# A change to a kernel

A Trainium2 kernel in raw Bass. Each change is traced through the code before it is run; then its result is given, and at the end why.

## The inputs

From the reference program:

~~~python
D_MODEL = 1024
BATCH = 1
SEQ = 256
DEPTH = 1
HEAD_DIM = 64
N_HEADS = D_MODEL // HEAD_DIM
N_HEADS_MOBA = N_HEADS // 2
N_HEADS_DIL = N_HEADS - N_HEADS_MOBA
MOBA_BLOCK = 256
MOBA_TOPK = 3
Q_BLOCK = 128
DILATED_BRANCHES = ((128, 1), (512, 4), (2048, 16))
D_FF = ((8 * D_MODEL // 3 + 255) // 256) * 256
ROPE_THETA = 10000.0
RMS_EPS = 1e-6
NEG_INF = -1e30
ATTN_SCALE = 1.0 / math.sqrt(HEAD_DIM)
kernel_name = "hybrid_moba_dilated_parallel_heads"
_drawn_inputs = setup_inputs
def setup_inputs(seed: int = 0) -> dict:
    key = jax.random.key(seed)
    ks = jax.random.split(key, 12)
    f32 = jnp.float32
    x = jax.random.normal(ks[0], (BATCH, SEQ, D_MODEL), f32)
    attn_norm = 1.0 + 0.02 * jax.random.normal(ks[1], (D_MODEL,), f32)
    w_in = jax.random.normal(ks[2], (D_MODEL, 3 * D_MODEL), f32) * D_MODEL ** -0.5
    moba_out_norm = 1.0 + 0.02 * jax.random.normal(ks[3], (N_HEADS_MOBA * HEAD_DIM,), f32)
    dil_out_norm = 1.0 + 0.02 * jax.random.normal(ks[4], (N_HEADS_DIL * HEAD_DIM,), f32)
    w_out = jax.random.normal(ks[5], (D_MODEL, D_MODEL), f32) * D_MODEL ** -0.5
    ffn_norm = 1.0 + 0.02 * jax.random.normal(ks[6], (D_MODEL,), f32)
    w_gate = jax.random.normal(ks[7], (D_MODEL, D_FF), f32) * D_MODEL ** -0.5
    w_up = jax.random.normal(ks[8], (D_MODEL, D_FF), f32) * D_MODEL ** -0.5
    w_down = jax.random.normal(ks[9], (D_FF, D_MODEL), f32) * D_FF ** -0.5
    final_norm = 1.0 + 0.02 * jax.random.normal(ks[10], (D_MODEL,), f32)
    return {"x": x, "attn_norm": attn_norm, "w_in": w_in,
            "moba_out_norm": moba_out_norm, "dil_out_norm": dil_out_norm,
            "w_out": w_out, "ffn_norm": ffn_norm, "w_gate": w_gate,
            "w_up": w_up, "w_down": w_down, "final_norm": final_norm}
def setup_inputs(seed=0):
    import zlib
    import numpy as np
    out = dict(_drawn_inputs(seed))
    spreads = {}
    factors = {'moba_out_norm': 5.565, 'dil_out_norm': 5.325, 'ffn_norm': 4.907, 'final_norm': 2.935}
    for name, (base, spread) in spreads.items():
        noise = np.random.default_rng([zlib.crc32(name.encode()), seed]).standard_normal(out[name].shape)
        drawn = base * np.exp(spread * noise) if base else spread * noise
        out[name] = __import__('jax').numpy.asarray(drawn.astype(out[name].dtype))
    for name, factor in factors.items():
        out[name] = (out[name] * factor).astype(out[name].dtype)
    return out
~~~

## The kernel

This version passes the check below.

~~~python
import concourse.bass as bass
from concourse import mybir
from contextlib import ExitStack
SEQ, D_MODEL, HEAD_DIM, D_FF = 256, 1024, 64, 2816
EPS = 1e-6
P = 128
SH = SEQ // P
KT = D_MODEL // P
NB = 512
GW = D_MODEL // 2
GH = GW // HEAD_DIM
HPAIRS = GH // 2
RING = 12
QUAD = 4
NQ = RING // QUAD
FC = 256
NCH = D_FF // FC
FT = FC // P
QKV_BLOCKS = 6 * KT
OUT_BLOCKS = KT * D_MODEL // NB
GU_BLOCKS = KT
DOWN_BLOCKS = FT * D_MODEL // NB
STEP_BLOCKS = GU_BLOCKS + DOWN_BLOCKS
FFN0 = QKV_BLOCKS + OUT_BLOCKS
STEP1 = FFN0 + GU_BLOCKS
LAG_HI, LAG_LO = 2, 4
BLOCKS = FFN0 + NCH * STEP_BLOCKS
PAIRS = BLOCKS // 2
HI0, LO0 = (STEP1 + RING - LAG_HI) // 2, (STEP1 + RING - LAG_LO) // 2
SC_TILES = 6
C_ID, C_COS, C_SIN, C_MASK = 0, P, P + SH * HEAD_DIM, P + 2 * SH * HEAD_DIM
MASK_W = P + SEQ
C_END = C_MASK + 2 * MASK_W
G_ATTN, G_MIX, G_FFN, G_END = 0, KT, 2 * KT, 3 * KT
PLAN = {
    7: [("take", 0)],
    12: [("turn", 0, 0, 0)],
    14: [("turn", 0, 0, 1)],
    15: [("take", 1)],
    20: [("turn", 0, 1, 0)],
    21: [("turn", 0, 1, 1)],
    22: [("score", 0, 0)],
    23: [("take", 2)],
    24: [("score", 0, 1)],
    25: [("probs", 0, 0)],
    26: [("probs", 0, 1), ("values", 0, 0)],
    27: [("values", 0, 1), ("score", 0, 2)],
    28: [("probs", 0, 2)],
    29: [("probs", 0, 3), ("values", 0, 2)],
    30: [("values", 0, 3)],
    31: [("probs", 0, 4), ("take", 3)],
    32: [("probs", 0, 5), ("values", 0, 4)],
    33: [("values", 0, 5)],
    34: [("oturn", 0, 0)],
    36: [("turn", 1, 0, 0)],
    37: [("turn", 1, 0, 1)],
    39: [("take", 4), ("oturn", 0, 1)],
    42: [("turn", 1, 1, 0)],
    44: [("turn", 1, 1, 1)],
    45: [("score", 1, 0)],
    47: [("score", 1, 1), ("take", 5)],
    48: [("probs", 1, 0)],
    49: [("probs", 1, 1), ("values", 1, 0)],
    50: [("values", 1, 1), ("score", 1, 2), ("probs", 1, 2)],
    51: [("probs", 1, 3), ("values", 1, 2), ("residual", 0)],
    52: [("values", 1, 3), ("oturn", 1, 0)],
    53: [("probs", 1, 4)],
    54: [("probs", 1, 5), ("values", 1, 4)],
    55: [("values", 1, 5), ("residual", 1), ("oturn", 1, 1)],
    59: [("residual", 2)],
    61: [("ffnturn", 0)],
    62: [("ffnturn", 1)],
    63: [("residual", 3)],
}
STEPS = [(i, item) for i in range(FFN0) for item in PLAN.get(i, [])]
TURNS = [item for _, item in STEPS if item[0] in ("turn", "probs", "oturn")]
BANK6 = {item: n for n, item in enumerate(TURNS)}
def attention_tile(u_tile):
    u, r = u_tile // 2, u_tile % 2
    if u == 0:
        return 0, [2 * i + r for i in range(4)], P
    return 1, [4 * (u - 1) + 2 * i + r for i in range(2)], SEQ
def build(nc, x, x_turned, weights, gains, final_norm, table, out):
    f32, f32r, bf16 = mybir.dt.float32, mybir.dt.float32r, mybir.dt.bfloat16
    ALU, ACT = mybir.AluOpType, mybir.ActivationFunctionType
    ctx = ExitStack()
    with ctx:
        def sb(name, shape, dt=f32):
            return ctx.enter_context(nc.sbuf_tensor(name, shape, dt))
        def sem(name):
            return ctx.enter_context(nc.semaphore(name))
        raw = sb("raw", [P, RING, NB])
        w_hi = sb("w_hi", [P, RING, NB], f32r)
        w_lo = sb("w_lo", [P, RING, NB], f32r)
        xs = sb("xs", [P, SH, D_MODEL])
        tab = sb("tab", [P, C_END])
        gain = sb("gain", [P, G_END])
        xT = sb("xT", [P, KT, SEQ])
        gain_out = sb("gain_out", [P, D_MODEL])
        scaled = sb("scaled", [P, 2, NB])
        x_hi = sb("x_hi", [P, KT, SEQ], f32r)
        x_lo = sb("x_lo", [P, KT, SEQ], f32r)
        o_hi = sb("o_hi", [P, KT, SEQ], f32r)
        o_lo = sb("o_lo", [P, KT, SEQ], f32r)
        qk = sb("qk", [P, 2, SH, GW])
        rot = sb("rot", [P, 2, SH, GW])
        rope_a = sb("rope_a", [P, GW])
        rope_b = sb("rope_b", [P, GW])
        vals = sb("vals", [P, 2, SH, GW])
        qkT = sb("qkT", [P, 2, 2, HPAIRS, SEQ])
        probs = sb("probs", [P, 4, NB])
        probsT = sb("probsT", [P, 2, NB])
        o_sb = sb("o_sb", [P, 2, SH, GW])
        neg_max = sb("neg_max", [P, 2, SH, GH])
        sums = sb("sums", [P, 2, SH, GH])
        rsums = sb("rsums", [P, 2, SH, GH])
        junk = sb("junk", [P, D_MODEL], bf16)
        silu = sb("silu", [P, SH, FC])
        hid = sb("hid", [P, SH, FC])
        h_hi = sb("h_hi", [P, FT * SH, P], f32r)
        h_lo = sb("h_lo", [P, FT * SH, P], f32r)
        ssq = sb("ssq", [P, 10])
        ssq2 = sb("ssq2", [P, 10])
        msq = sb("msq", [P, 10])
        rstd = sb("rstd", [P, 10])
        neg_half = sb("neg_half", [P, 10])
        bank = [ctx.enter_context(nc.psum_tensor(f"bank{i}", [P, NB], f32)) for i in range(8)]
        hidden = (h_hi[:].rearrange("p a s -> p (a s)"), h_lo[:].rearrange("p a s -> p (a s)"))
        hidden_last = (o_hi[:, 0:FT, :].rearrange("p a s -> p (a s)"), o_lo[:, 0:FT, :].rearrange("p a s -> p (a s)"))
        ident = tab[:, C_ID:C_ID + P]
        raw_full = [sem(f"raw_full{i}") for i in range(NQ)]
        in_x = [sem(f"in_x{s}") for s in range(SH)]
        in_xT = [sem(f"in_xT{j}") for j in range(KT // 2)]
        raw_first = sem("raw_first")
        in_gain = sem("in_gain")
        in_ident = sem("in_ident")
        in_tab = sem("in_tab")
        in_gout = sem("in_gout")
        hi_ready = sem("hi_ready")
        lo_ready = sem("lo_ready")
        blk_done = sem("blk_done")
        xt_pe = sem("xt_pe")
        xt_gained = sem("xt_gained")
        xt_hi = sem("xt_hi")
        xt_lo = sem("xt_lo")
        taken = sem("taken")
        rope_mul = sem("rope_mul")
        rotated = sem("rotated")
        b6_full = sem("b6_full")
        b6_free = sem("b6_free")
        scored = sem("scored")
        max_ready = sem("max_ready")
        exp_done = sem("exp_done")
        valued = sem("valued")
        rsum_ready = sem("rsum_ready")
        o_ready = sem("o_ready")
        ot_hi = sem("ot_hi")
        ot_lo = sem("ot_lo")
        sq_done = sem("sq_done")
        consts_ready = sem("consts_ready")
        msq_step = sem("msq_step")
        rstd_ready = sem("rstd_ready")
        res_done = sem("res_done")
        silu_done = sem("silu_done")
        hid_ready = sem("hid_ready")
        ht_pe = sem("ht_pe")
        ht_hi = sem("ht_hi")
        ht_lo = sem("ht_lo")
        fin_ready = sem("fin_ready")
        out_sent = sem("out_sent")
        RSTD_ORDER = ["attn", "o00", "o01", "o10", "o11", "ffn", "final"]
        rstd_count = {n: i + 1 for i, n in enumerate(RSTD_ORDER)}
        block = ctx.enter_context(nc.Block())
        @block.sync
        def _(sp):
            def load_xT(j):
                sp.dma_start(xT[:, 2 * j:2 * j + 2, :], x_turned[:, 2 * j:2 * j + 2, :]).then_inc(in_xT[j], 16)
            def quad(q, pos):
                sp.dma_start(raw[:, pos * QUAD:(pos + 1) * QUAD, :].rearrange("p b n -> p (b n)"),
                             weights[bass.ds(q, 1), :, :].rearrange("q p n -> (q p) n")).then_inc(raw_full[pos], 16)
            load_xT(0)
            sp.dma_start(raw[:, 0:2, :].rearrange("p b n -> p (b n)"), weights[0, :, 0:2 * NB]).then_inc(raw_first, 16)
            load_xT(1)
            sp.dma_start(raw[:, 2:4, :].rearrange("p b n -> p (b n)"),
                         weights[0, :, 2 * NB:4 * NB]).then_inc(raw_full[0], 16)
            load_xT(2)
            quad(1, 1)
            load_xT(3)
            quad(2, 2)
            for s in range(SH):
                sp.dma_start(xs[:, s, :], x[0, s * P:(s + 1) * P, :]).then_inc(in_x[s], 16)
            with sp.Fori(1, BLOCKS // RING) as r:
                for pos in range(NQ):
                    sp.wait_ge(lo_ready, r * (RING // 2) + (2 * pos + 2 - RING // 2))
                    quad(r * NQ + pos, pos)
            for q in range(BLOCKS // RING * NQ, BLOCKS // QUAD):
                sp.wait_ge(lo_ready, 2 * q - 4)
                quad(q, q % NQ)
            for s in range(SH):
                for n in range(2):
                    sp.wait_ge(fin_ready, 2 * s + n + 1)
                    sp.dma_start(out[0, s * P:(s + 1) * P, n * NB:(n + 1) * NB],
                                 xs[:, s, n * NB:(n + 1) * NB]).then_inc(out_sent, 16)
            sp.wait_ge(out_sent, 16 * 2 * SH)
        @block.tensor
        def _(pe):
            def three_pass(dst, a_hi, a_lo, slot, first, last):
                w1, w2 = w_hi[:, slot, :], w_lo[:, slot, :]
                pe.matmul(dst, a_hi, w1, start=first, stop=False)
                pe.matmul(dst, a_hi, w2, start=False, stop=False)
                return pe.matmul(dst, a_lo, w1, start=False, stop=last)
            def x_turn(j):
                dst = bank[4 + j]
                for a in range(2):
                    for s in range(SH):
                        kt = 2 * j + a
                        ins = pe.transpose(dst[:, a * SEQ + s * P:a * SEQ + (s + 1) * P],
                                           xs[:, s, kt * P:(kt + 1) * P], ident)
                ins.then_inc(xt_pe, 1)
            def item(it):
                kind = it[0]
                if kind == "turn":
                    _, g, qk_i, s = it
                    if it == TURNS[0]:
                        pe.wait_ge(in_ident, 16)
                    pe.wait_ge(rotated, g * 4 + qk_i * 2 + s + 1)
                    if BANK6[it]:
                        pe.wait_ge(b6_free, BANK6[it])
                    for p in range(HPAIRS):
                        ins = pe.transpose(bank[6][:, p * P:(p + 1) * P], rot[:, qk_i, s, p * P:(p + 1) * P], ident)
                    ins.then_inc(b6_full, 1)
                elif kind == "score":
                    _, g, u = it
                    pe.wait_ge(b6_free, BANK6[("turn", g, 1, 1)] + 1)
                    done = (g * 3 + u) * 2
                    if done:
                        pe.wait_ge(max_ready, done)
                    half, _, keys = attention_tile(2 * u)
                    for i in range(NB // keys):
                        for r in range(2):
                            head = attention_tile(2 * u + r)[1][i]
                            rows = slice(64 * r, 64 * r + 64)
                            ins = pe.matmul(bank[4 + r][:, i * keys:(i + 1) * keys],
                                            qkT[rows, g, 0, head // 2, half * P:(half + 1) * P],
                                            qkT[rows, g, 1, head // 2, 0:keys], start=True, stop=True)
                    ins.then_inc(scored, 1)
                elif kind == "probs":
                    _, g, t = it
                    T = g * SC_TILES + t
                    pe.wait_ge(exp_done, T + 1)
                    pe.wait_ge(b6_free, BANK6[it])
                    for i in range(NB // P):
                        ins = pe.transpose(bank[6][:, i * P:(i + 1) * P], probs[:, T % 4, i * P:(i + 1) * P], ident)
                    ins.then_inc(b6_full, 1)
                elif kind == "values":
                    _, g, t = it
                    T = g * SC_TILES + t
                    half, heads, keys = attention_tile(t)
                    pe.wait_ge(b6_free, BANK6[("probs", g, t)] + 1)
                    if t == 0:
                        pe.wait_ge(taken, 2 * (3 * g + 2) + 2)
                    if t in (0, 2) and T:
                        pe.wait_ge(o_ready, g * 2 + half)
                    kb = keys // P
                    for i, head in enumerate(heads):
                        for b in range(kb):
                            at = (i * kb + b) * P
                            ins = pe.matmul(bank[7][:, head * HEAD_DIM:(head + 1) * HEAD_DIM],
                                            probsT[:, T % 2, at:at + P],
                                            vals[:, g, b, head * HEAD_DIM:(head + 1) * HEAD_DIM],
                                            start=(b == 0), stop=(b == kb - 1))
                    ins.then_inc(valued, 1)
                elif kind == "oturn":
                    _, g, s = it
                    pe.wait_ge(o_ready, g * 2 + s + 1)
                    pe.wait_ge(b6_free, BANK6[it])
                    for k in range(KT // 2):
                        ins = pe.transpose(bank[6][:, k * P:(k + 1) * P], o_sb[:, g, s, k * P:(k + 1) * P], ident)
                    ins.then_inc(b6_full, 1)
                elif kind == "ffnturn":
                    n = it[1]
                    pe.wait_ge(res_done, 6 + 2 * (n // 2))
                    if n == 2:
                        pe.wait_ge(b6_free, len(TURNS))
                    x_turn(n)
            def qkv_block(i):
                j, k = i // KT, i % KT
                if k % 2 == 0:
                    pe.wait_ge(lo_ready, i // 2 + 1)
                if j == 0:
                    pe.wait_ge(xt_lo, k + 1)
                if j >= 2 and k == 0:
                    pe.wait_ge(taken, 2 * (j - 2) + 2)
                for s in range(SH):
                    cols = slice(s * P, (s + 1) * P)
                    ins = three_pass(bank[2 * (j % 2) + s][:], x_hi[:, k, cols], x_lo[:, k, cols], i % RING,
                                     k == 0, k == KT - 1)
                ins.then_inc(blk_done, 1)
            def out_block(i, s):
                t = i - QKV_BLOCKS
                g, n, kk = t // 8, t // 4 % 2, t % 4
                if s == 0 and kk % 2 == 0:
                    pe.wait_ge(lo_ready, i // 2 + 1)
                if n == 0 and kk == 0:
                    pe.wait_ge(ot_lo, 2 * g + s + 1)
                if kk == 0:
                    if g == 0:
                        pe.wait_ge(taken, 8 + 2 * n + s + 1)
                    else:
                        pe.wait_ge(res_done, 2 * n + s + 1)
                k, cols = g * 4 + kk, slice(s * P, (s + 1) * P)
                ins = three_pass(bank[2 * n + s][:], o_hi[:, k, cols], o_lo[:, k, cols], i % RING, kk == 0, kk == 3)
                if s == SH - 1:
                    ins.then_inc(blk_done, 1)
            for i in range(QKV_BLOCKS):
                qkv_block(i)
                for it in PLAN.get(i, []):
                    item(it)
            for i in range(QKV_BLOCKS, QKV_BLOCKS + OUT_BLOCKS // 2):
                for s in range(SH):
                    out_block(i, s)
                for it in PLAN.get(i, []):
                    item(it)
            for i in range(QKV_BLOCKS + OUT_BLOCKS // 2, FFN0, QUAD):
                for s in range(SH):
                    for b in range(QUAD):
                        out_block(i + b, s)
                        if s == SH - 1:
                            for it in PLAN.get(i + b, []):
                                item(it)
            def gate_up(pair0, k, slot, first_chunk):
                if k % 2 == 0:
                    pe.wait_ge(lo_ready, pair0 + (k // 2 + 1))
                    if first_chunk:
                        pe.wait_ge(xt_lo, KT + k // 2 + 1)
                for s in range(SH):
                    cols = slice(s * P, (s + 1) * P)
                    ins = three_pass(bank[4 + s][:], x_hi[:, k, cols], x_lo[:, k, cols], slot, k == 0, k == KT - 1)
                ins.then_inc(blk_done, 1)
            def turn_hidden(c, c_is_zero):
                pe.wait_ge(hid_ready, c * 2 + 2)
                if c_is_zero:
                    pe.wait_ge(xt_gained, 4)
                else:
                    pe.wait_ge(ht_lo, c)
                for t in range(FT):
                    for s in range(SH):
                        ins = pe.transpose(bank[6][:, (t * SH + s) * P:(t * SH + s + 1) * P],
                                           hid[:, s, t * P:(t + 1) * P], ident)
                ins.then_inc(ht_pe, 1)
            def down(c, pair0, slot0, first, last):
                for t in range(FT):
                    pe.wait_ge(lo_ready, pair0 + (t + 1))
                    if t == 0:
                        pe.wait_ge(ht_lo, c + 1)
                    for n in range(2):
                        for s in range(SH):
                            ins = three_pass(bank[2 * n + s][:], h_hi[:, t * SH + s, :], h_lo[:, t * SH + s, :],
                                             slot0 + 2 * t + n, first and t == 0, False)
                        ins.then_inc(blk_done, 1)
                    if last and t == 0:
                        turn_hidden(NCH - 1, False)
            def step(c, first=False, last=False):
                pair0 = c * (STEP_BLOCKS // 2) + (STEP1 - STEP_BLOCKS) // 2
                pe.wait_ge(hid_ready, c * 2)
                for k in range(KT):
                    gate_up(pair0, k, k, False)
                    if k == 1:
                        turn_hidden(c - 1, first)
                down(c - 1, pair0 + GU_BLOCKS // 2, GU_BLOCKS, first, last)
            pe.wait_ge(xt_gained, 2)
            for k in range(KT):
                gate_up(FFN0 // 2, k, (FFN0 + k) % RING, True)
                if k == 1:
                    item(("ffnturn", 2))
                    item(("ffnturn", 3))
            pe.wait_ge(res_done, 8)
            step(1, first=True)
            with pe.Fori(2, NCH - 1) as c:
                step(c)
            step(NCH - 1, last=True)
            pe.wait_ge(lo_ready, PAIRS)
            pe.wait_ge(ht_lo, NCH)
            for s in range(SH):
                for n in range(2):
                    for t in range(FT):
                        cols = slice((t * SH + s) * P, (t * SH + s + 1) * P)
                        ins = three_pass(bank[2 * n + s][:], hidden_last[0][:, cols], hidden_last[1][:, cols],
                                         2 * t + n, False, t == FT - 1)
                    ins.then_inc(blk_done, 1)
        @block.scalar
        def _(act):
            act.dma_start(gain[:], gains[:, :]).then_inc(in_gain, 16)
            act.dma_start(tab[:, 0:P], table[:, 0:P]).then_inc(in_ident, 16)
            act.dma_start(tab[:, P:C_END], table[:, P:C_END]).then_inc(in_tab, 16)
            def split_hi(slot, pos, quad_round, done):
                if quad_round is not None:
                    act.wait_ge(raw_full[pos], quad_round)
                if done is not None:
                    act.wait_ge(blk_done, done)
                act.activation(w_hi[:, slot:slot + 2, :], raw[:, slot:slot + 2, :], ACT.Copy).then_inc(hi_ready, 1)
            def split_pair(p):
                q = p // 2
                if p == 0:
                    act.wait_ge(raw_first, 16)
                split_hi(2 * p % RING, q % NQ, 16 * (q // NQ + 1) if p else None,
                         2 * p - 10 if p >= RING // 2 else None)
            def xt_upper(n):
                act.wait_ge(xt_gained, n + 1)
                act.activation(x_hi[:, 2 * n:2 * n + 2, :].rearrange("p k s -> p (k s)"),
                               scaled[:, n % 2, :], ACT.Copy).then_inc(xt_hi, 1)
            squared = [0]
            def sum_squares(src, width, dst):
                if squared[0]:
                    act.wait_ge(sq_done, squared[0])
                squared[0] += 1
                act.activation(junk[:, 0:width], src, ACT.Square, accum_out=dst).then_inc(sq_done, 1)
            act.wait_ge(in_gain, 16)
            for n in range(KT // 2):
                act.wait_ge(in_xT[n], 16)
                for k in (2 * n, 2 * n + 1):
                    act.activation(x_hi[:, k, :], xT[:, k, :], ACT.Copy,
                                   scale=gain[:, G_ATTN + k:G_ATTN + k + 1]).then_inc(xt_hi, 1)
                split_pair(n)
            for p in range(KT // 2, (RING - LAG_HI) // 2):
                split_pair(p)
            for s in range(SH):
                act.wait_ge(in_x[s], 16)
                sum_squares(xs[:, s, :], D_MODEL, ssq[:, s:s + 1])
            def residual_squares(n):
                for s in range(SH):
                    act.wait_ge(res_done, 4 + 2 * n + s + 1)
                    sum_squares(xs[:, s, n * NB:(n + 1) * NB], NB, (ssq2 if n else ssq)[:, 6 + s:7 + s])
            def item(it):
                kind = it[0]
                if kind == "take":
                    j = it[1]
                    g, w = j // 3, j % 3
                    act.wait_ge(blk_done, j * KT + KT)
                    act.wait_ge(rstd_ready, rstd_count["attn"])
                    for s in range(SH):
                        if w < 2:
                            if g:
                                act.wait_ge(rotated, w * 2 + s + 1)
                            dst = qk[:, w, s, :]
                        else:
                            dst = vals[:, g, s, :]
                        act.activation(dst, bank[2 * (j % 2) + s][:], ACT.Copy,
                                       scale=rstd[:, s:s + 1]).then_inc(taken, 1)
                elif kind == "turn":
                    _, g, qk_i, s = it
                    act.wait_ge(b6_full, BANK6[it] + 1)
                    act.activation(qkT[:, g, qk_i, :, s * P:(s + 1) * P],
                                   bank[6][:].rearrange("p (h s) -> p h s", h=HPAIRS), ACT.Copy,
                                   scale=1.0 if qk_i else HEAD_DIM ** -0.5).then_inc(b6_free, 1)
                elif kind == "score":
                    _, g, u = it
                    for t in (2 * u, 2 * u + 1):
                        half, heads, keys = attention_tile(t)
                        T = g * SC_TILES + t
                        act.wait_ge(max_ready, T + 1)
                        for i, head in enumerate(heads):
                            piece = probs[:, T % 4, i * keys:(i + 1) * keys]
                            ins = act.activation(piece, piece, ACT.Exp, bias=neg_max[:, g, half, head:head + 1],
                                                 scale=-1.0, accum_out=sums[:, g, half, head:head + 1])
                        ins.then_inc(exp_done, 1)
                elif kind == "oturn":
                    _, g, s = it
                    n = g * 2 + s
                    sum_squares(o_sb[:, g, s, :], GW, ssq[:, 2 + n:3 + n])
                    act.wait_ge(b6_free, BANK6[it] + 1)
                    act.activation(o_hi[:, g * 4:g * 4 + 4, s * P:(s + 1) * P],
                                   scaled[:, n % 2, :].rearrange("p (k s) -> p k s", k=4), ACT.Copy).then_inc(ot_hi, 1)
                elif kind == "residual" and it[1] == 2:
                    residual_squares(0)
                elif kind == "ffnturn":
                    xt_upper(it[1])
            for i in range(FFN0):
                if i % 2:
                    split_pair((i - 1 + RING - LAG_HI) // 2)
                for it in PLAN.get(i, []):
                    if it[0] == "oturn":
                        act.wait_ge(o_ready, it[1] * 2 + it[2] + 1)
                    item(it)
            def gated(c, done, first):
                act.wait_ge(blk_done, done)
                if first:
                    act.wait_ge(rstd_ready, rstd_count["ffn"])
                for s in range(SH):
                    if not first:
                        act.wait_ge(hid_ready, c * 2 + (s - 1))
                    act.activation(silu[:, s, :], bank[4 + s][:, 0:FC], ACT.Silu,
                                   scale=rstd[:, 6 + s:7 + s]).then_inc(silu_done, 1)
            def hidden_hi(c, dst=hidden[0]):
                act.wait_ge(ht_pe, c + 1)
                act.activation(dst, bank[6][:], ACT.Copy).then_inc(ht_hi, 1)
            split_pair(37)
            split_pair(38)
            item(("ffnturn", 2))
            item(("ffnturn", 3))
            residual_squares(1)
            split_pair(39)
            split_pair(40)
            act.dma_start(gain_out[:], final_norm.partition_broadcast(P)).then_inc(in_gout, 16)
            gated(0, STEP1, True)
            def step(c, pairs):
                def split(m):
                    if m < pairs:
                        q = (HI0 + m) // 2
                        split_hi(2 * (HI0 + m) % RING, q % NQ, c * 16 + 16 * (q // NQ),
                                 c * STEP_BLOCKS + (2 * (HI0 + m) - 10 - STEP_BLOCKS))
                split(0)
                hidden_hi(c - 1)
                for m in range(1, 4):
                    split(m)
                gated(c, c * STEP_BLOCKS + (STEP1 - STEP_BLOCKS + GU_BLOCKS), False)
                split(4)
                split(5)
            with act.Fori(1, NCH - 1) as c:
                step(c, 6)
            step(NCH - 1, PAIRS - HI0 - (NCH - 2) * STEP_BLOCKS // 2)
            hidden_hi(NCH - 1, hidden_last[0])
            for s in range(SH):
                for n in range(2):
                    act.wait_ge(res_done, 8 + 2 * s + n + 1)
                    sum_squares(xs[:, s, n * NB:(n + 1) * NB], NB, (ssq2 if n else ssq)[:, 8 + s:9 + s])
        @block.vector
        def _(dve):
            def split_lo(slot, ready):
                dve.wait_ge(hi_ready, ready)
                dve.tensor_tensor(w_lo[:, slot:slot + 2, :], raw[:, slot:slot + 2, :],
                                  w_hi[:, slot:slot + 2, :].bitcast(f32), ALU.subtract).then_inc(lo_ready, 1)
            def split_pair(p):
                split_lo(2 * p % RING, p + 1)
            def xt_scale(n):
                col = G_FFN + 2 * n
                dve.wait_ge(xt_pe, n + 1)
                if n < 2:
                    dve.wait_ge(ot_lo, n + 3)
                else:
                    dve.wait_ge(xt_lo, KT + n - 1)
                dve.tensor_tensor(scaled[:, n % 2, :].rearrange("p (k s) -> p k s", k=2),
                                  bank[4 + n][:].rearrange("p (k s) -> p k s", k=2),
                                  gain[:, col:col + 2].unsqueeze(2).to_broadcast([P, 2, SEQ]),
                                  ALU.mult).then_inc(xt_gained, 1)
            def xt_lower(n):
                dst = slice(2 * n, 2 * n + 2)
                dve.wait_ge(xt_hi, KT + n + 1)
                dve.tensor_tensor(x_lo[:, dst, :].rearrange("p k s -> p (k s)"), scaled[:, n % 2, :],
                                  x_hi[:, dst, :].bitcast(f32).rearrange("p k s -> p (k s)"),
                                  ALU.subtract).then_inc(xt_lo, 1)
            for n in range(KT // 2):
                for k in (2 * n, 2 * n + 1):
                    dve.wait_ge(xt_hi, k + 1)
                    dve.scalar_tensor_tensor(x_lo[:, k, :], xT[:, k, :], gain[:, G_ATTN + k:G_ATTN + k + 1],
                                             x_hi[:, k, :].bitcast(f32), ALU.mult, ALU.subtract).then_inc(xt_lo, 1)
                split_pair(n)
            def rotate(g, w, s):
                n = g * 4 + w * 2 + s
                src = qk[:, w, s, :].rearrange("p (h d) -> p h d", h=GH)
                swapped = qk[:, w, s, :].rearrange("p (h a d) -> p h a d", h=GH, a=2)[:, :, ::-1, :]
                cos = tab[:, C_COS + s * HEAD_DIM:C_COS + (s + 1) * HEAD_DIM]
                sin = tab[:, C_SIN + s * HEAD_DIM:C_SIN + (s + 1) * HEAD_DIM]
                dve.wait_ge(taken, 2 * (3 * g + w) + s + 1)
                if n:
                    dve.wait_ge(rotated, n)
                dve.tensor_tensor(rope_a[:].rearrange("p (h d) -> p h d", h=GH), src,
                                  cos.unsqueeze(1).to_broadcast([P, GH, HEAD_DIM]), ALU.mult).then_inc(rope_mul, 1)
                dve.tensor_tensor(rope_b[:].rearrange("p (h a d) -> p h a d", h=GH, a=2), swapped,
                                  sin.rearrange("p (a d) -> p a d", a=2).unsqueeze(1)
                                  .to_broadcast([P, GH, 2, HEAD_DIM // 2]), ALU.mult).then_inc(rope_mul, 1)
                dve.wait_ge(rope_mul, 2 * n + 2)
                if g:
                    dve.wait_ge(b6_full, BANK6[("turn", 0, w, s)] + 1)
                dve.tensor_tensor(rot[:, w, s, :], rope_a[:], rope_b[:], ALU.add).then_inc(rotated, 1)
            def item(it):
                kind = it[0]
                if kind == "take" and it[1] % 3 < 2:
                    if it[1] == 0:
                        dve.wait_ge(in_tab, 16)
                    for s in range(SH):
                        rotate(it[1] // 3, it[1] % 3, s)
                elif kind == "score":
                    _, g, u = it
                    dve.wait_ge(scored, g * 3 + u + 1)
                    for t in (2 * u, 2 * u + 1):
                        half, heads, keys = attention_tile(t)
                        T = g * SC_TILES + t
                        if T >= 4:
                            old = (("probs", 0, T - 4) if T - 4 < SC_TILES else ("probs", 1, T - 4 - SC_TILES))
                            dve.wait_ge(b6_full, BANK6[old] + 1)
                        m0 = C_MASK + g * MASK_W + half * P
                        for i, head in enumerate(heads):
                            ins = dve.tensor_tensor_reduce(
                                out=probs[:, T % 4, i * keys:(i + 1) * keys],
                                in0=bank[4 + t % 2][:, i * keys:(i + 1) * keys], in1=tab[:, m0:m0 + keys],
                                scale=-1.0, scalar=3.0e38, op0=ALU.add, op1=ALU.min,
                                accum_out=neg_max[:, g, half, head:head + 1])
                        ins.then_inc(max_ready, 1)
                elif kind == "probs":
                    T = it[1] * SC_TILES + it[2]
                    dve.wait_ge(b6_full, BANK6[it] + 1)
                    if T >= 2:
                        dve.wait_ge(valued, T - 1)
                    dve.tensor_copy(probsT[:, T % 2, :], bank[6][:]).then_inc(b6_free, 1)
                elif kind == "values" and it[2] in (1, SC_TILES - 1):
                    _, g, t = it
                    half = attention_tile(t)[0]
                    n = g * 2 + half
                    dve.wait_ge(exp_done, g * SC_TILES + t + 1)
                    dve.reciprocal(rsums[:, g, half, :], sums[:, g, half, :]).then_inc(rsum_ready, 1)
                    dve.wait_ge(valued, g * SC_TILES + t + 1)
                    dve.wait_ge(rsum_ready, n + 1)
                    dve.tensor_tensor(o_sb[:, g, half, :].rearrange("p (h d) -> p h d", h=GH),
                                      bank[7][:].rearrange("p (h d) -> p h d", h=GH),
                                      rsums[:, g, half, :].unsqueeze(2).to_broadcast([P, GH, HEAD_DIM]),
                                      ALU.mult).then_inc(o_ready, 1)
                elif kind == "oturn":
                    _, g, s = it
                    n = g * 2 + s
                    col = G_MIX + 4 * g
                    dve.wait_ge(b6_full, BANK6[it] + 1)
                    if n >= 2:
                        dve.wait_ge(ot_lo, n - 1)
                    dve.tensor_tensor(scaled[:, n % 2, :].rearrange("p (k s) -> p k s", k=4),
                                      bank[6][:].rearrange("p (k s) -> p k s", k=4),
                                      gain[:, col:col + 4].unsqueeze(2).to_broadcast([P, 4, P]),
                                      ALU.mult).then_inc(b6_free, 1)
                    dve.wait_ge(ot_hi, n + 1)
                    dve.tensor_tensor(o_lo[:, g * 4:g * 4 + 4, s * P:(s + 1) * P],
                                      scaled[:, n % 2, :].rearrange("p (k s) -> p k s", k=4),
                                      o_hi[:, g * 4:g * 4 + 4, s * P:(s + 1) * P].bitcast(f32),
                                      ALU.subtract).then_inc(ot_lo, 1)
                elif kind == "residual":
                    g, n = it[1] // 2, it[1] % 2
                    dve.wait_ge(blk_done, QKV_BLOCKS + 8 * g + 4 * n + 4)
                    for s in range(SH):
                        dve.wait_ge(rstd_ready, rstd_count[f"o{g}{s}"])
                        if g:
                            dve.wait_ge(res_done, 2 * n + s + 1)
                        cols = xs[:, s, n * NB:(n + 1) * NB]
                        dve.scalar_tensor_tensor(cols, bank[2 * n + s][:], rstd[:, 2 + 2 * g + s:3 + 2 * g + s], cols,
                                                 ALU.mult, ALU.add).then_inc(res_done, 1)
                elif kind == "ffnturn":
                    xt_scale(it[1])
                    xt_lower(it[1])
            for i in range(FFN0):
                if i % 2:
                    split_pair((i - 1 + RING - LAG_LO) // 2)
                for it in PLAN.get(i, []):
                    item(it)
            def multiply(c):
                for s in range(SH):
                    dve.wait_ge(silu_done, c * 2 + (s + 1))
                    dve.scalar_tensor_tensor(hid[:, s, :], bank[4 + s][:, FC:2 * FC], rstd[:, 6 + s:7 + s],
                                             silu[:, s, :], ALU.mult, ALU.mult).then_inc(hid_ready, 1)
            def hidden_lo(c, parts=hidden):
                dve.wait_ge(ht_hi, c + 1)
                dve.tensor_tensor(parts[1], bank[6][:], parts[0].bitcast(f32), ALU.subtract).then_inc(ht_lo, 1)
            split_pair(36)
            split_pair(37)
            item(("ffnturn", 2))
            item(("ffnturn", 3))
            split_pair(38)
            split_pair(39)
            multiply(0)
            def step(c, pairs):
                def split(m):
                    if m < pairs:
                        split_lo(2 * (LO0 + m) % RING, c * (STEP_BLOCKS // 2) + (LO0 + m + 1 - STEP_BLOCKS // 2))
                split(0)
                hidden_lo(c - 1)
                for m in range(1, 4):
                    split(m)
                multiply(c)
                split(4)
                split(5)
            with dve.Fori(1, NCH - 1) as c:
                step(c, 6)
            step(NCH - 1, PAIRS - LO0 - (NCH - 2) * STEP_BLOCKS // 2)
            hidden_lo(NCH - 1, hidden_last)
            for s in range(SH):
                for n in range(2):
                    cols = xs[:, s, n * NB:(n + 1) * NB]
                    dve.wait_ge(blk_done, BLOCKS - 4 + 2 * s + n + 1)
                    dve.tensor_tensor(cols, bank[2 * n + s][:], cols, ALU.add).then_inc(res_done, 1)
            dve.wait_ge(in_gout, 16)
            for s in range(SH):
                dve.wait_ge(rstd_ready, rstd_count["final"] + s)
                for n in range(2):
                    cols = xs[:, s, n * NB:(n + 1) * NB]
                    dve.scalar_tensor_tensor(cols, cols, rstd[:, 8 + s:9 + s], gain_out[:, n * NB:(n + 1) * NB],
                                             ALU.mult, ALU.mult).then_inc(fin_ready, 1)
        @block.gpsimd
        def _(pool):
            pool.memset(neg_half[:], -0.5).then_inc(consts_ready, 1)
            pool.wait_ge(consts_ready, 1)
            made = [0]
            def link(ins):
                made[0] += 1
                ins.then_inc(msq_step, 1)
                pool.wait_ge(msq_step, made[0])
            def inverse_rms(cols, width, squares, parts):
                pool.wait_ge(sq_done, squares)
                c = slice(*cols)
                src = ssq[:, c]
                if parts == 2:
                    link(pool.tensor_tensor(ssq[:, c], ssq[:, c], ssq2[:, c], ALU.add))
                link(pool.tensor_scalar(msq[:, c], src, 1.0 / width, EPS, ALU.mult, ALU.add))
                pool.tensor_tensor(rstd[:, c], msq[:, c], neg_half[:, c], ALU.pow).then_inc(rstd_ready, 1)
            inverse_rms((0, 2), D_MODEL, 2, 1)
            for n in range(4):
                inverse_rms((2 + n, 3 + n), GW, 3 + n, 1)
            inverse_rms((6, 8), D_MODEL, 10, 2)
            for s in range(SH):
                inverse_rms((8 + s, 9 + s), D_MODEL, 12 + 2 * s, 2)
def kernel(**inputs):
    import numpy as np
    import concourse.bacc as bacc
    from concourse.bass_utils import run_bass_kernel_spmd
    table = np.zeros((P, C_END), np.float32)
    table[:, C_ID:C_ID + P] = np.eye(P)
    inv_freq = np.float32(10000.0) ** (-np.arange(0, HEAD_DIM, 2, dtype=np.float32) / np.float32(HEAD_DIM))
    ang = np.arange(SEQ, dtype=np.float32)[:, None] * inv_freq[None, :].astype(np.float32)
    half = HEAD_DIM // 2
    for s in range(SH):
        a = ang[s * P:(s + 1) * P]
        c0, s0 = C_COS + s * HEAD_DIM, C_SIN + s * HEAD_DIM
        table[:, c0:c0 + half] = table[:, c0 + half:c0 + HEAD_DIM] = np.cos(a)
        table[:, s0 + half:s0 + HEAD_DIM] = np.sin(a)
        table[:, s0:s0 + half] = -np.sin(a)
    t, k = np.arange(SEQ)[:, None], np.arange(SEQ)[None, :]
    rel = t - k
    seen = [(rel >= 0).astype(int), sum(((rel >= 0) & (rel <= w) & (rel % d == 0)).astype(int)
                                        for w, d in ((128, 1), (512, 4), (2048, 16)))]
    for g in range(2):
        m = np.where(seen[g] > 0, np.log(np.maximum(seen[g], 1)), -1e30).astype(np.float32)
        m0 = C_MASK + g * MASK_W
        table[:, m0:m0 + P] = m[:P, :P]
        table[:, m0 + P:m0 + MASK_W] = m[P:, :]
    nc = bacc.Bacc("TRN2", target_bir_lowering=False, num_devices=1)
    get = {n: np.ascontiguousarray(a) for n, a in inputs.items()}
    def quads(w):
        return [np.concatenate(list(w[i:i + QUAD]), axis=1) for i in range(0, len(w), QUAD)]
    loads = []
    for j in range(6):
        c0 = (j % 3) * D_MODEL + (j // 3) * GW
        loads += quads(get["w_in"][:, c0:c0 + NB].reshape(KT, P, NB))
    for g in range(2):
        for n in range(2):
            loads += quads(get["w_out"][g * GW:(g + 1) * GW, n * NB:(n + 1) * NB].reshape(4, P, NB))
    def gate_up(c):
        cols = slice(c * FC, (c + 1) * FC)
        return quads(np.concatenate([get["w_gate"][:, cols], get["w_up"][:, cols]], axis=1).reshape(KT, P, NB))
    def down(c):
        w = get["w_down"][c * FC:(c + 1) * FC].reshape(FT, P, 2, NB).transpose(0, 2, 1, 3)
        return quads(w.reshape(FT * 2, P, NB))
    loads += gate_up(0)
    for c in range(1, NCH):
        loads += gate_up(c) + down(c - 1)
    loads += down(NCH - 1)
    x = get["x"]
    x_turned = x[0].T.reshape(KT, P, SEQ).transpose(1, 0, 2)
    gains = np.concatenate([get[n].reshape(-1, P) for n in ("attn_norm", "moba_out_norm", "dil_out_norm",
                                                            "ffn_norm")]).T
    arrays, args = {}, []
    for name, a in (("x", x), ("x_turned", x_turned), ("weights", np.stack(loads)), ("gains", gains),
                    ("final_norm", get["final_norm"]), ("table", table)):
        a = arrays[f"in_{name}"] = np.ascontiguousarray(a)
        args.append(nc.dram_tensor(f"in_{name}", a.shape, mybir.dt.from_np(a.dtype), kind="ExternalInput").ap())
    args.append(nc.dram_tensor("out_0", (1, SEQ, D_MODEL), mybir.dt.float32, kind="ExternalOutput").ap())
    build(nc, *args)
    r = run_bass_kernel_spmd(nc, [arrays], core_ids=[0])
    return r.results[0]["out_0"]
~~~

## The check

Each version is built for the chip and then run in the instruction-level simulator with its race detector on. The run must end, and the outputs must be finite and agree with the reference within bounds. A version can fail by a data race, a semaphore race, a deadlock, NaN or inf, wrong values, a read of memory that it has not written, or a refusal by the build. The simulator fills memory that was never written with NaN and refuses most reads of bytes that still belong to an earlier tile. The race detector takes semaphore waits and drains, with what follows from them, as order. Queue order serves between TensorE's matmuls and transposes, except in the row-tile case below; on another engine it does not order a compute instruction's write after an earlier compute instruction's read, whatever the distance. It also counts as data races, when nothing orders them, two engines on one PSUM bank and 32-partition quadrant, reads included; two matmuls from different row tiles of one tiling mode into one bank and quadrant; and two Pool instructions in which different Q7 cores both read or both write the same 16 partitions, the cores being counted from each operand's start partition. A wait on an engine's compute instruction covers its earlier compute instructions. Most reads of SBUF or PSUM bytes last written under another tensor's name are refused, padding included.

## Change 1, to the kernel above

~~~diff
--- before.py
+++ after.py
@@ -58,15 +58,16 @@
     42: [("turn", 1, 1, 0)],
     44: [("turn", 1, 1, 1)],
     45: [("score", 1, 0)],
-    47: [("score", 1, 1), ("take", 5)],
-    48: [("probs", 1, 0)],
-    49: [("probs", 1, 1), ("values", 1, 0)],
-    50: [("values", 1, 1), ("score", 1, 2), ("probs", 1, 2)],
-    51: [("probs", 1, 3), ("values", 1, 2), ("residual", 0)],
-    52: [("values", 1, 3), ("oturn", 1, 0)],
-    53: [("probs", 1, 4)],
-    54: [("probs", 1, 5), ("values", 1, 4)],
-    55: [("values", 1, 5), ("residual", 1), ("oturn", 1, 1)],
+    46: [("score", 1, 1)],
+    47: [("take", 5), ("probs", 1, 0)],
+    48: [("probs", 1, 1), ("score", 1, 2), ("values", 1, 0)],
+    49: [("values", 1, 1), ("probs", 1, 2)],
+    50: [("probs", 1, 3), ("values", 1, 2)],
+    51: [("values", 1, 3), ("residual", 0), ("probs", 1, 4)],
+    52: [("oturn", 1, 0)],
+    53: [("probs", 1, 5), ("values", 1, 4)],
+    54: [("values", 1, 5)],
+    55: [("residual", 1), ("oturn", 1, 1)],
     59: [("residual", 2)],
     61: [("ffnturn", 0)],
     62: [("ffnturn", 1)],
@@ -140,7 +141,6 @@
         lo_ready = sem("lo_ready")
         blk_done = sem("blk_done")
         xt_pe = sem("xt_pe")
-        xt_gained = sem("xt_gained")
         xt_hi = sem("xt_hi")
         xt_lo = sem("xt_lo")
         taken = sem("taken")
@@ -328,19 +328,15 @@
                         if s == SH - 1:
                             for it in PLAN.get(i + b, []):
                                 item(it)
-            def gate_up(pair0, k, slot, first_chunk):
-                if k % 2 == 0:
-                    pe.wait_ge(lo_ready, pair0 + (k // 2 + 1))
-                    if first_chunk:
-                        pe.wait_ge(xt_lo, KT + k // 2 + 1)
-                for s in range(SH):
-                    cols = slice(s * P, (s + 1) * P)
-                    ins = three_pass(bank[4 + s][:], x_hi[:, k, cols], x_lo[:, k, cols], slot, k == 0, k == KT - 1)
-                ins.then_inc(blk_done, 1)
+            def gate_up(k, s, slot):
+                cols = slice(s * P, (s + 1) * P)
+                ins = three_pass(bank[4 + s][:], x_hi[:, k, cols], x_lo[:, k, cols], slot, k == 0, k == KT - 1)
+                if s == SH - 1:
+                    ins.then_inc(blk_done, 1)
             def turn_hidden(c, c_is_zero):
                 pe.wait_ge(hid_ready, c * 2 + 2)
                 if c_is_zero:
-                    pe.wait_ge(xt_gained, 4)
+                    pe.wait_ge(xt_lo, 2 * KT)
                 else:
                     pe.wait_ge(ht_lo, c)
                 for t in range(FT):
@@ -362,18 +358,35 @@
                         turn_hidden(NCH - 1, False)
             def step(c, first=False, last=False):
                 pair0 = c * (STEP_BLOCKS // 2) + (STEP1 - STEP_BLOCKS) // 2
-                pe.wait_ge(hid_ready, c * 2)
-                for k in range(KT):
-                    gate_up(pair0, k, k, False)
-                    if k == 1:
+                for h in range(2):
+                    for s in range(SH):
+                        if h == 0:
+                            pe.wait_ge(hid_ready, c * 2 + (s - 1))
+                        for k in range(QUAD * h, QUAD * h + QUAD):
+                            if s == 0 and k % 2 == 0:
+                                pe.wait_ge(lo_ready, pair0 + (k // 2 + 1))
+                            gate_up(k, s, k)
+                    if h == 0:
                         turn_hidden(c - 1, first)
                 down(c - 1, pair0 + GU_BLOCKS // 2, GU_BLOCKS, first, last)
-            pe.wait_ge(xt_gained, 2)
-            for k in range(KT):
-                gate_up(FFN0 // 2, k, (FFN0 + k) % RING, True)
+            def first_chunk(k, s):
+                if s == 0:
+                    if k % 2 == 0:
+                        pe.wait_ge(lo_ready, FFN0 // 2 + k // 2 + 1)
+                    pe.wait_ge(xt_lo, KT + k + 1)
+                if k == 0 and s == 1:
+                    pe.wait_ge(xt_lo, KT + 4)
+                gate_up(k, s, (FFN0 + k) % RING)
+            pe.wait_ge(xt_lo, KT + 2)
+            for k in range(QUAD):
+                for s in range(SH):
+                    first_chunk(k, s)
                 if k == 1:
                     item(("ffnturn", 2))
                     item(("ffnturn", 3))
+            for s in range(SH):
+                for k in range(QUAD, KT):
+                    first_chunk(k, s)
             pe.wait_ge(res_done, 8)
             step(1, first=True)
             with pe.Fori(2, NCH - 1) as c:
@@ -405,10 +418,12 @@
                     act.wait_ge(raw_first, 16)
                 split_hi(2 * p % RING, q % NQ, 16 * (q // NQ + 1) if p else None,
                          2 * p - 10 if p >= RING // 2 else None)
-            def xt_upper(n):
-                act.wait_ge(xt_gained, n + 1)
-                act.activation(x_hi[:, 2 * n:2 * n + 2, :].rearrange("p k s -> p (k s)"),
-                               scaled[:, n % 2, :], ACT.Copy).then_inc(xt_hi, 1)
+            def ffn_turn(n):
+                act.wait_ge(xt_pe, n + 1)
+                for a in range(2):
+                    k = 2 * n + a
+                    act.activation(x_hi[:, k, :], bank[4 + n][:, a * SEQ:(a + 1) * SEQ], ACT.Copy,
+                                   scale=gain[:, G_FFN + k:G_FFN + k + 1]).then_inc(xt_hi, 1)
             squared = [0]
             def sum_squares(src, width, dst):
                 if squared[0]:
@@ -474,14 +489,14 @@
                 elif kind == "residual" and it[1] == 2:
                     residual_squares(0)
                 elif kind == "ffnturn":
-                    xt_upper(it[1])
+                    ffn_turn(it[1])
             for i in range(FFN0):
-                if i % 2:
-                    split_pair((i - 1 + RING - LAG_HI) // 2)
                 for it in PLAN.get(i, []):
                     if it[0] == "oturn":
                         act.wait_ge(o_ready, it[1] * 2 + it[2] + 1)
                     item(it)
+                if i % 2:
+                    split_pair((i - 1 + RING - LAG_HI) // 2)
             def gated(c, done, first):
                 act.wait_ge(blk_done, done)
                 if first:
@@ -532,23 +547,13 @@
                                   w_hi[:, slot:slot + 2, :].bitcast(f32), ALU.subtract).then_inc(lo_ready, 1)
             def split_pair(p):
                 split_lo(2 * p % RING, p + 1)
-            def xt_scale(n):
-                col = G_FFN + 2 * n
-                dve.wait_ge(xt_pe, n + 1)
-                if n < 2:
-                    dve.wait_ge(ot_lo, n + 3)
-                else:
-                    dve.wait_ge(xt_lo, KT + n - 1)
-                dve.tensor_tensor(scaled[:, n % 2, :].rearrange("p (k s) -> p k s", k=2),
-                                  bank[4 + n][:].rearrange("p (k s) -> p k s", k=2),
-                                  gain[:, col:col + 2].unsqueeze(2).to_broadcast([P, 2, SEQ]),
-                                  ALU.mult).then_inc(xt_gained, 1)
-            def xt_lower(n):
-                dst = slice(2 * n, 2 * n + 2)
-                dve.wait_ge(xt_hi, KT + n + 1)
-                dve.tensor_tensor(x_lo[:, dst, :].rearrange("p k s -> p (k s)"), scaled[:, n % 2, :],
-                                  x_hi[:, dst, :].bitcast(f32).rearrange("p k s -> p (k s)"),
-                                  ALU.subtract).then_inc(xt_lo, 1)
+            def ffn_turn(n):
+                for a in range(2):
+                    k = 2 * n + a
+                    dve.wait_ge(xt_hi, KT + k + 1)
+                    dve.scalar_tensor_tensor(x_lo[:, k, :], bank[4 + n][:, a * SEQ:(a + 1) * SEQ],
+                                             gain[:, G_FFN + k:G_FFN + k + 1], x_hi[:, k, :].bitcast(f32),
+                                             ALU.mult, ALU.subtract).then_inc(xt_lo, 1)
             for n in range(KT // 2):
                 for k in (2 * n, 2 * n + 1):
                     dve.wait_ge(xt_hi, k + 1)
@@ -642,13 +647,12 @@
                         dve.scalar_tensor_tensor(cols, bank[2 * n + s][:], rstd[:, 2 + 2 * g + s:3 + 2 * g + s], cols,
                                                  ALU.mult, ALU.add).then_inc(res_done, 1)
                 elif kind == "ffnturn":
-                    xt_scale(it[1])
-                    xt_lower(it[1])
+                    ffn_turn(it[1])
             for i in range(FFN0):
+                for it in PLAN.get(i, []):
+                    item(it)
                 if i % 2:
                     split_pair((i - 1 + RING - LAG_LO) // 2)
-                for it in PLAN.get(i, []):
-                    item(it)
             def multiply(c):
                 for s in range(SH):
                     dve.wait_ge(silu_done, c * 2 + (s + 1))
~~~

### Trace

1. The hunks in order.
 - PLAN 46..55: moves group 1 items. It touches banks 4/5, 6, 7, `probs`, `probsT`, and the order of `TURNS`/`BANK6`.
 - `xt_gained` is removed.
 - PE `gate_up(k, s, slot)` loses its waits. `turn_hidden` waits `xt_lo >= 16`.
 - PE `step` goes s-major within halves of four k. `first_chunk` is new.
 - ACT `ffn_turn` reads banks 4+n and writes `x_hi` twice per n (`xt_hi` +2).
 - ACT and DVE loops: `split_pair` now follows the PLAN items.
 - DVE `ffn_turn` reads banks 4+n and writes `x_lo` (`xt_lo` +2).

2. TURNS order. Old group 1: turns, probs 0, 1, 2, 3, oturn 0, probs 4, 5, oturn 1. New: probs 0 (47), 1 (48), 2 (49), 3 (50), 4 (51), oturn 0 (52), probs 5 (53), oturn 1 (55). Group 0 has turns 0-3, probs 4-9, oturn(0,0) 10, turn(1,0,0) 11, turn(1,0,1) 12, oturn(0,1) 13, turns 14, 15. Group 1 then has probs 16-20, oturn(1,0) 21, probs5 22, oturn(1,1) 23, so `len(TURNS)` = 24. Each wait is `b6_free >= BANK6`, so every use of bank 6 waits for the release of the one before it. The releasers are ACT (turn) and DVE (probs, oturn), each gated by `b6_full`, so the increments stay serial.

3. Does PE's PLAN order deadlock with ACT and DVE? All three walk the same PLAN.
 - Score(1,1) at 46: PE waits `max_ready` 8, DVE's score(1,0) at 45. That DVE item waits `b6_full` for probs(0,2) and (0,3), old. Fine.
 - DVE score(1,1) has T=8, 9 and waits on probs(0,4) and (0,5), done at 31/32. Fine.
 - Item 47: DVE take 5 has w=2, so nothing. ACT take 5 waits `blk_done` 48, which needs block 47 done on PE; PE's block 47 precedes its items. PE probs(1,0) needs `exp_done` 7, from ACT score(1,0) at 45.
 - Item 48: PE does probs(1,1) (`exp_done` 8), then score(1,2) with `max_ready` 10, from DVE score(1,1) at 46. Then values(1,0) waits `b6_free` 17, DVE probs(1,0) at 47, which needs `valued >= 5`, from values(0,4).
 - DVE at 48: probs(1,1), then score(1,2), T=10, 11, waiting on `b6_full` of probs(1,0) and (1,1), indices 16 and 17; both are issued on PE before score(1,2). DVE probs(1,1) has T=7 and waits `valued` 6, values(0,5). No cycle.
 - ACT at 48: score(1,2) waits `max_ready` 11.

4. Items 49-55.
 - DVE at 49: values(1,1) waits `exp_done` 8 and `valued` 8. PE at 49 does values(1,1), needing `b6_free` 18 from DVE at 48, then probs(1,2). DVE then does probs(1,2), T=8, `valued` 7.
 - PE at 50: probs(1,3), then values(1,2) with `o_ready` 3 (g*2+half=3), from DVE values(1,1) at 49. Tile 2 belongs to u=1, so half is 1 and n=3, and values(1,1) produced n=2, giving `o_ready` 3.
 - DVE at 50: probs(1,3), T=9, waits `valued` 8.
 - PE at 51: values(1,3), probs(1,4). DVE at 51: residual 0 waits `blk_done` 48+4=52, and PE finished block 51 before its items. `rstd_ready` for o00 and o01 comes from group 0, oturn squares at 34 and 39. Then probs(1,4), T=10, `valued` 9.
 - PE at 52: oturn(1,0) waits `o_ready` 3 and `b6_free` 21. ACT and DVE follow: DVE `b6_full` 22, `ot_lo` 1. ACT waits `b6_free` 22. DVE waits `ot_hi` 3.
 - PE at 53: probs(1,5) waits `b6_free` 22, then values(1,4). DVE probs(1,5), T=11, waits `valued` 10, values(1,3) at 51. At 54: values(1,5); DVE's normalise uses `valued` 12.
 - At 55: residual 1 waits `blk_done` 56, then oturn(1,1).

5. `probs` buffer reuse with slot T%4: DVE's T=10 overwrites slot 2, last used by T=6, whose PE read is covered by `b6_full` of probs(1,0). Its ACT exp precedes that read. `probsT` T%2 is covered by `valued >= T-1`, with values in order T. `max_ready` 10 before score(1,2) frees banks 4/5 of DVE reads. PE's own writes lie in two row tiles, r on separate banks 4 and 5; unchanged.

6. Loop-order change: can moving `split_pair` after items deadlock? PE block i even needs `lo_ready >= i/2+1`, pair i/2. DVE splits pair (i-1+8)/2 after odd i's items, so pair i/2 is split at index i-7. DVE items at up to i-7 must not need PE block ≥ i. Item i' needs PE only up to item i', after block i', except in the n-major part: for blocks 56-63, PE runs four blocks for s=0, then s=1, with items in the s=1 pass. Items 59, 61, 62 then need up to block 59 or 63. DVE at 59 residual 2 needs `blk_done` 48+8+4=60. PE blocks 56-59 need pairs 28, 29, split at odd index 49 and 51. Blocks 60-63 need pairs 30, 31, at 53, 55. Good.
 ACT pair (i-1+10)/2 waits `blk_done` 2p-10 = i-1, blocks before i. ACT items at i: take needs `blk_done` i+1. DVE pair p needs `hi_ready` p+1; the ACT order has pair p at index 2p-9, DVE at 2p-7. DVE at 55 residual 1: fine. ACT items waiting on DVE: score at 48 waits DVE's item at 48. DVE at 47 splits pair 27, ACT split it at 45. No cross wait. DVE oturn at 55 waits `ot_hi` 4, ACT at 55 item, before ACT's pair 32.

7. FFN turns. ffnturn 0 sits at PLAN 61, 1 at 62, both before residual 3 at 63. PE waits `res_done >= 6` for n 0 and 1: residual 2 gives 5, 6 at DVE 59. PE's item at 61 occurs in the s=1 pass after out_block 61; DVE residual 2 needs only `blk_done` 60. x_turn(0) writes bank 4. Earlier DVE reads of banks 4/5 are scores, with `max_ready` 12 not waited directly, but `res_done` 6 from DVE follows in-order scores and a wait covers earlier ones. Banks 6, 7 for n=2, 3: `b6_free` 24, `res_done` 8; bank 7's last read precedes too.
 ACT `ffn_turn` reads bank 4 after `xt_pe` 1; DVE reads it after `xt_hi` KT+k+1. With k=0: DVE waits 9, satisfied after ACT's first activation (a=0), while ACT's second activation (a=1, columns 256..511 of bank 4) can run at the same moment. ACT read of bank 4 against DVE read of bank 4, same quadrants: is that ordered? DVE's a=0 `scalar_tensor_tensor` waits only `xt_hi` 9. ACT's a=1 waits only `xt_pe` 1, long met, and nothing on `xt_lo`. So the two reads of one PSUM bank have no order.

8. Does any other line close it? ACT between a=0 and a=1 has no wait. DVE's only wait is `xt_hi >= KT+k+1`; for k=0 it is 9, and `xt_hi` starts at 8 after the attention turns, so 9 is ACT's k=0. The conflicting pair is ACT `bank[4][:, 256:512]` and DVE `bank[4][:, 0:256]`, all 128 partitions. The Trainium skill (PSUM) states that ScalarE and VectorE reads of one bank × quadrant collide even at disjoint columns, and that guarding goes by bank. The check counts reads included. Before the change, DVE's `xt_scale` alone read the bank. The same holds for n=1, 2, 3.

9. Remaining places. PE `first_chunk` (0, 0) writes bank 4 after `xt_lo` 10, and bank 5 at s=1 after 12; DVE's later reads imply ACT's earlier ones. `turn_hidden` after `xt_lo` 16 frees bank 6. ffnturn 2/3 after k=1 precede the waits for k=4 (`xt_lo` 13). Step s=0 waits `hid_ready` 2c-1, s=1 waits 2c. `x_hi` rewriting: PE's qkv reads are behind `blk_done` waits. `h_hi` is untouched. No further failure shows.

10. Forecast: the reordering and removed waits close, and values look equivalent. The unordered ACT and DVE reads of banks 4-7 in `ffn_turn` are expected to be reported first, as a PSUM bank conflict, since the DVE wait is met exactly when ACT starts its second half.

Verdict before the run: it fails with a data race (chance of passing: 5 in 100).

### Result

The version failed with a data race.

~~~text
PsumBankConflict: PSUM bank conflict (core 0): DVE READ(bank4) and the earlier Activation READ(bank4) both use PSUM bank 4, partitions 0-31, and nothing orders them: the earlier instruction is Activation instruction #112 and engine DVE is only synchronized with Activation instructions through #111.
Prior Instruction I-1450 : ACT Activation out=[dt.float32r@x_hi_set+256:[[2048, 128], [1, 256]]] in=[dt.float32@bank4_set+256:[[512, 128], [1, 256]], 0, dt.float32@gain_set+17:[[24, 128], [1, 1]], 0] func=ActivationFunctionType.Copy  update:S[xt_hi]++1
Current Instruction I-1849 : DVE TensorScalarPtr wait:S[xt_hi]>=9 out=[dt.float32r@x_lo_set:[[2048, 128], [1, 256]]] in=[dt.float32@bank4_set:[[512, 128], [1, 256]], dt.float32@gain_set+16:[[24, 128], [1, 1]], dt.float32@x_hi_set:[[2048, 128], [1, 256]]] op0=AluOpType.mult reverse0=False op1=AluOpType.subtract reverse1=False apply_transpose=False is_tensor_scalar_addr=False is_scalar_tensor_tensor=True is_tensor_tensor_scan=False negate_second_output=False  update:S[xt_lo]++1
~~~

## Trying a fix

Steps 7 and 8 of the trace found this fault. The Activation read of bank4 from +256 is the k=1 half, and instruction #111 is likely k=0, where `xt_hi>=9` stops. DVE must wait until both ACT halves of bank `4 + n` finish, a count of `KT + 2 * n + 2`, for all four n.

~~~diff
--- before.py
+++ after.py
@@ -551,5 +551,5 @@
                 for a in range(2):
                     k = 2 * n + a
-                    dve.wait_ge(xt_hi, KT + k + 1)
+                    dve.wait_ge(xt_hi, KT + 2 * n + 2)
                     dve.scalar_tensor_tensor(x_lo[:, k, :], bank[4 + n][:, a * SEQ:(a + 1) * SEQ],
                                              gain[:, G_FFN + k:G_FFN + k + 1], x_hi[:, k, :].bitcast(f32),
~~~

The waits become 10, 12, 14 and 16, so each DVE read of bank `4 + n` follows both ACT reads, while ACT may go on to another bank. ACT's two activations wait only for `xt_pe`, so no cycle forms, and `xt_hi` ends at exactly 16. PE already waits on `xt_lo` before it reuses these banks. What remains is a second fault, hidden by the first, in the s-major steps or the moved splits; their waits recount as sufficient. Chance of passing: 90 in 100.

The patched version passed the check.

The run confirms that this check finds no other fault in the printed program; the patched version was not run on a chip. The patch cures the fault: for each n both DVE reads follow both ACT reads of `bank[4 + n]`. Inside the loop the second wait repeats the first and adds nothing. It gives up DVE's work on the first half during ACT's second activation; the rest of the change stays, and no other place needs mending.

## Why change 1 failed

The rule comes from the PSUM page of the Trainium skill: ScalarE and VectorE must be kept apart by bank and quadrant, since two reads collide even at disjoint columns. Before the change ACT read `scaled`, not the bank, so DVE's `xt_scale` was the only reader of the turned `xs` in each bank.

On a chip the page measures such overlapping reads as raising `PSUM_COLLISION`, mostly with wrong data. Whether these two overlap in time there was not tried.

The trace in hindsight. The forecast before the change's run was right. Step 7 decided the case by following k=0, and step 8 confirmed that no line orders the two reads.

Two deciding counts of step 6 hold. DVE splits pair (j+7)/2 at odd j, so for even i pair i/2 falls at j = i-7; and ACT has pair p at index 2p-9.

The patched version keeps the PLAN reordering, the moved `split_pair` calls and the new PE waits. Its pass settles, for this check, the deadlock and reuse doubts of steps 3 to 6 and 9, though no run tested those hunks one by one.

To carry over. When a change makes ScalarE and VectorE both access one PSUM bank in pieces, check that every access by one engine is ordered, before or after, with every access by the other to the same bank and quadrant. A wait for only the piece that is needed may leave the other pieces unordered.
